# A change to a kernel

A Trainium2 kernel in raw Bass. Each change is traced through the code before it is run; then its result is given, and at the end why.

## The inputs

From the reference program:

~~~python
D_MODEL = 2048
BATCH = 1
SEQ = 256
DEPTH = 1
MIX_WIDTH = D_MODEL
POOL_WIDTH = MIX_WIDTH // 2
POOL_WINDOWS = (2, 4, 8, 16)
POOL_GROUP = POOL_WIDTH // len(POOL_WINDOWS)
ATTN_WIDTH = MIX_WIDTH - POOL_WIDTH
HEAD_DIM = 128
N_HEADS = ATTN_WIDTH // HEAD_DIM
DILATED_PATTERNS = ((128, 1), (512, 4), (2048, 16))
MAX_WINDOW = max(w for w, _ in DILATED_PATTERNS)
Q_BLOCK = 128
IN_WIDTH = POOL_WIDTH + 3 * ATTN_WIDTH
D_FF = 4 * D_MODEL
NORM_EPS = 1e-6
N_MEM = 256
D_MIX = D_MODEL
D_DELTA = D_MIX // 2
D_CONV = D_MIX - D_DELTA
DN_HEADS = 8
DN_HEAD_DIM = D_DELTA // DN_HEADS
DN_CONV_W = 4
DN_CHUNK = 64
CF_CONV_W = 31
XA_HEADS = 4
XA_HEAD_DIM = D_MODEL // XA_HEADS
D_FF_2 = 4 * D_MODEL
EPS = 1e-6
D_IN = 4 * D_DELTA + 2 * DN_HEADS + 2 * D_CONV
_drawn_inputs = setup_inputs
def setup_inputs(seed=0):
    out = dict(first_inputs(seed))
    for name, value in second_inputs(seed + 1).items():
        if name != "x":
            out[name + "_2"] = value
    return out
def setup_inputs(seed=0):
    import zlib
    import numpy as np
    out = dict(_drawn_inputs(seed))
    spreads = {}
    factors = {'norm_mix_g_2': 3.596,
     'dn_norm_g_2': 8.0,
     'cf_dw_b_2': 3.221,
     'cf_ln_g_2': 20.3,
     'cf_ln_b_2': 23.556,
     'norm_xa_g_2': 8.0,
     'norm_mem_g_2': 8.0,
     'norm_mlp_g_2': 12.62,
     'norm_final_g_2': 22.649}
    for name, (base, spread) in spreads.items():
        noise = np.random.default_rng([zlib.crc32(name.encode()), seed]).standard_normal(out[name].shape)
        drawn = base * np.exp(spread * noise) if base else spread * noise
        out[name] = __import__('jax').numpy.asarray(drawn.astype(out[name].dtype))
    for name, factor in factors.items():
        out[name] = (out[name] * factor).astype(out[name].dtype)
    return out
~~~

## The kernel

This version passes the check below. Parts that the changes do not touch are left out, as marked.

~~~python
from contextlib import ExitStack
import numpy as np
import concourse.bass as bass
from concourse import mybir
F32 = mybir.dt.float32
F32R = mybir.dt.float32r
ACT = mybir.ActivationFunctionType
ALU = mybir.AluOpType
AX_X = mybir.AxisListType.X
P = 128
T = 256
TT = T // P
D = 2048
KT = D // P
# ... lines 15 to 18 left out
COLS = 1024
BANK = 512
STEP = 2
NRAW = 5
NSPLIT = 3
AHEAD = 1
UPS = 4
UPT = BANK // P
# ... lines 27 to 40 left out
def shape_constants():
# ... lines 42 to 52 left out
    squares = np.stack([np.asarray(m, np.float32) for m in mats], 1)
# ... lines 54 to 64 left out
    return squares, alibi, np.ascontiguousarray(pool_t, np.float32)
class Own:
    def __init__(self, eng, sem):
        self.eng, self.sem, self.n = eng, sem, 0
    def mark(self, ins):
        self.n += 1
        ins.then_inc(self.sem, 1)
    def wait(self):
        self.eng.wait_ge(self.sem, self.n)
def build(nc, x, mem, vectors, squares, alibi, pool_avg, w_in, pool_w, pool_scale, w_out, w_up, w_down,
          final_g, w_in2, a_log, dt_bias, w_out2, wq, wk, wv, wo, w1, w2, final_g2, out):
    ctx = ExitStack()
    with ctx:
        def sem(name):
            return ctx.enter_context(nc.semaphore(name))
# ... lines 80 to 84 left out
        X = at("residual", [P, TT, D], 0)
        HX = at("stationary", [P, KT, 2, T], 16, F32R)
        HHI, HLO = HX[:, :, 0, :], HX[:, :, 1, :]
        RAW = at("weights_raw", [P, NRAW, STEP, COLS], 48)
        WLO = at("weights_lo", [P, NRAW, STEP, COLS], 48, F32R)
        WHI = at("weights_hi", [P, NSPLIT, STEP, COLS], 88, F32R)
        SQ = at("squares", [P, 11, P], 112)
        VEC = at("vectors", [P, 4, P], 117.5)
        VEC_RAW = at("vectors_raw", [P, 4, P], 121.5 + 84)
# ... lines 94 to 100 left out
        IDENT, TRI, SAME, NEGMASK, ONES = (SQ[:, n, :] for n in range(5))
# ... lines 102 to 177 left out
        BARAW = at("w_ba", [P, KT, NBA], slot(10) + 2)
        BAHI = at("w_ba_hi", [P, KT, NBA], slot(10) + 3, F32R)
        BALO = at("w_ba_lo", [P, KT, NBA], slot(10) + 4, F32R)
# ... lines 181 to 197 left out
        l2r = small("l2r", [P, 2, U16])
        osum = small("osum", [P, U16])
        orst = small("orst", [P, U16])
        KV = at("kv", [P, 4, TT, COLS], slot(1))
        V_0, K_0, K_1, V_1 = (KV[:, n] for n in range(4))
        KXT = at("kx_t", [P, KT, T], slot(8))
        QX = at("qx", [P, TT, D], slot(5))
        QXT = at("qx_t", [P, KT, T], slot(2))
        PX = at("probs", [P, 2, TT, T], slot(7))
        PXT = at("xprobs_t", [P, 2, TT, T], slot(7) + 4)
# ... lines 208 to 214 stand in the diff
        ba_landed = sem("ba_landed")
        gates_landed = sem("gates_landed")
        final_landed = sem("final_landed")
        mem_landed = sem("mem_landed")
        raw_landed = [sem(f"raw_landed{n}") for n in range(NRAW)]
        out_landed = sem("out_landed")
        hi_ready = sem("hi_ready")
        lo_ready = sem("lo_ready")
        w_used = sem("w_used")
        t0_done = sem("t0_done")
        out0 = sem("out0")
        out1 = sem("out1")
        vec_turned = sem("vec_turned")
        zeros_ready = sem("zeros_ready")
        first_landed = sem("first_landed")
        first_hi = sem("first_hi")
        first_lo = sem("first_lo")
# ... lines 232 to 238 left out
        vec_ready = sem("vec_ready")
# ... lines 240 to 243 left out
        ht_hi = sem("ht_hi")
        ht_lo = sem("ht_lo")
# ... lines 246 to 358 left out
        PS = D // (STEP * P)
# ... lines 360 to 362 left out
        HALF_STEPS = 4 * PS + 2 * (HK // STEP)
        UP_PASSES = HALF // BANK
        HALF_PASSES = UP_PASSES + 2
# ... lines 366 to 378 left out
        (H_IN, H_OUT, H_MLP, H_IN2, H_MEM, H_OUT2, H_XQ, H_XO, H_MLP2) = range(9)
        (N_IN, N_ATT, N_POOL, N_MLP, N_F1, N_IN2, N_MEM, N_XQ, N_MLP2, N_F2) = range(NORMS)
        G_IN, G_OUT, G_MLP, G_IN2, G_XQ, G_MEM, G_MLP2, G_F1 = 0, 16, 32, 48, 64, 80, 96, 112
        G_DN = P + CONV * QK_TILES + 3 * HEADS
        def gain(k):
            return VEC[:, k // P, k % P:k % P + 1]
        def rstd_of(n, t):
            return rstd[:, TT * n + t:TT * n + t + 1]
        def tap(j, c):
            return VEC[:, 1, j * QK_TILES + c:j * QK_TILES + c + 1]
        def dw_vec(n, c):
            k = CONV * QK_TILES + n * HEADS + c
            return VEC[:, 1, k:k + 1]
        def dw_tap(j, c):
            k = j * HEADS + c
            return VEC[:, 2 + k // 124, k % 124:k % 124 + 1]
        def blocks(w, j=STEP):
            return w.rearrange("(s j p) n -> s p j n", j=j, p=P)
# ... lines 397 to 404 stand in the diff
                sp.dma_start(RAW[:, s % NRAW], src).then_inc(raw_landed[s % NRAW], 16)
            def load_pass(s0, w, c0, first=0):
# ... lines 407 to 413 stand in the diff
                    sp.wait_ge(w_used, s - NRAW + 1)
                dst = RAW[:, s % NRAW].rearrange("p j (h c) -> p (j h) c", c=BANK)
                sp.dma_start(dst, src).then_inc(raw_landed[s % NRAW], 16)
            def load_mlp(s0, up, down):
                rows = down.rearrange("(h s j p) n -> h s p j n", h=2, j=STEP, p=P)
                for half in range(2):
                    h0 = s0 + half * HALF_STEPS
                    for p in range(UP_PASSES):
                        c0 = half * HALF + p * BANK
                        for k in range(UPS):
                            load_up(h0 + p * UPS + k, blocks(up, KT // UPS)[k, :, :, c0:c0 + BANK])
                    for d in range(2):
                        for k in range(HK // STEP):
                            load(h0 + 4 * PS + d * (HK // STEP) + k, rows[half, k, :, :, d * COLS:(d + 1) * COLS])
            first = blocks(w_in)[0, :, :, IN_COLS[0] * COLS:(IN_COLS[0] + 1) * COLS]
            sp.dma_start(RAW[:, 0, 0], first[:, 0]).then_inc(first_landed, 16)
            sp.dma_start(RAW[:, 0, 1], first[:, 1]).then_inc(raw_landed[0], 16)
            load_x(1)
            for n in range(4):
                for k in range(PS):
                    if (n, k) != (0, 0):
                        load(S_IN + n * PS + k, blocks(w_in)[k, :, :, IN_COLS[n] * COLS:(IN_COLS[n] + 1) * COLS])
# ... lines 436 to 441 stand in the diff
                load_pass(S_OUT + n * PS, w_out, n * COLS, PS // 2)
            load_mlp(S_MLP, w_up, w_down)
            for n in range(6):
                load_pass(S_IN2 + n * PS, w_in2, IN2_COLS[n])
            for n in range(4):
                load_pass(S_KV + n * PS, wk if n < 2 else wv, (n % 2) * COLS)
            for n in range(2):
                load_pass(S_OUT2 + n * PS, w_out2, n * COLS)
            for n in range(2):
                load_pass(S_Q + n * PS, wq, n * COLS)
# ... lines 452 to 454 left out
            for t in range(TT):
                sp.wait_ge(early_final, t + 1)
                sp.dma_start(out[t * P:(t + 1) * P, 0:COLS], X[:, t, 0:COLS]).then_inc(out_landed, 16)
            sp.wait_ge(out_landed, 16 * 2 * TT)
        @block.gpsimd
        def _(pool):
            own = Own(pool, pool_own)
            pool.memset(halves[:], -0.5).then_inc(halves_ready, 1)
            pool.wait_ge(hi_ready, NRAW)
# ... lines 464 to 469 left out
            def root(n, width, power=None, times=None):
                cols = slice(TT * n, TT * n + TT)
                power = halves[:, 0:TT] if power is None else power
                pool.wait_ge(sq_done, TT * (n + 1))
                own.mark(pool.tensor_scalar(ms[:, cols], ss[:, cols], 1.0 / width, EPS, ALU.mult, ALU.add))
                own.wait()
                pool.wait_ge(halves_ready, 2)
                last = pool.tensor_tensor(rstd[:, cols], ms[:, cols], power, ALU.pow)
                if times is not None:
                    own.mark(last)
                    own.wait()
                    last = pool.tensor_tensor(rstd[:, cols], rstd[:, cols], rstd[:, TT * times:TT * times + TT], ALU.mult)
# ... lines 482 to 493 left out
            pool.dma_start(out.rearrange("(t p) d -> p t d", p=P), X[:]).then_inc(parked, 16)
# ... lines 495 to 499 left out
            own.mark(pool.tensor_scalar(l2[:], l2[:], EPS, None, ALU.add))
            own.wait()
            for n in range(2):
                own.mark(pool.tensor_tensor(l2r[:, n, :], l2[:, n, :], halves[:, 0:U16], ALU.pow))
# ... lines 504 to 507 left out
            pool.wait_ge(turned, KT // 2 * (H_MEM + 1))
# ... lines 509 to 515 left out
            own.mark(pool.tensor_scalar(osum[:], osum[:], 1.0 / HD, EPS, ALU.mult, ALU.add))
# ... lines 517 to 519 left out
            pool.dma_start(X[:], out.rearrange("(t p) d -> p t d", p=P)).then_inc(x_back, 16)
# ... lines 521 to 525 left out
            for t in range(TT):
                pool.wait_ge(last_sq, t + 1)
                own.mark(pool.tensor_scalar(ss_part[:, t:t + 1], ss[:, TT * N_F2 + t:TT * N_F2 + t + 1], D * EPS, None, ALU.add))
            for t in range(TT):
                col = slice(TT * N_F2 + t, TT * N_F2 + t + 1)
                part = ss_part[:, t:t + 1]
                own.wait()
                pool.wait_ge(last_sq, TT + 2 * t + 1)
                own.mark(pool.tensor_tensor(part, part, ss_last[:, t, 0:1], ALU.add))
                own.wait()
                pool.wait_ge(last_sq, TT + 2 * t + 2)
                own.mark(pool.tensor_scalar(ms[:, col], ss_last[:, t, 1:2], part, 1.0 / D, ALU.add, ALU.mult))
                own.wait()
# ... lines 539 to 549 stand in the diff
            def turn_tiles(src, first, end, group):
                for k in range(first, end):
                    for t in range(TT):
                        b = 4 * group + (k % (KT // 2)) // 2
                        last = pe.transpose(ps[:, b, (k % 2) * T + t * P:(k % 2) * T + (t + 1) * P], src(k, t), IDENT)
                    if k % 2:
                        last.then_inc(turned, 1)
            def stationary(h, k=KT):
# ... lines 558 to 567 stand in the diff
                before = [n for n in range(p) if GROUPS[n] == group]
                for t, o_free in enumerate((out0, out1)):
                    if t and between:
                        between()
                    if first and before:
                        pe.wait_ge(o_free, before[-1] + 1)
# ... lines 574 to 583 stand in the diff
                            o = ps[:, 4 * group + 2 * t + c, :]
                            pe.matmul(o, xh, WHI[:, slot, j, c * BANK:(c + 1) * BANK], start=first and j == 0, stop=False)
                            pe.matmul(o, xh, WLO[:, low, j, c * BANK:(c + 1) * BANK], start=False, stop=False)
                        for c in range(2):
                            o = ps[:, 4 * group + 2 * t + c, :]
                            mm = pe.matmul(o, xl, WHI[:, slot, j, c * BANK:(c + 1) * BANK], start=False, stop=last and j == STEP - 1)
                    if last and t == 0:
# ... lines 591 to 596 stand in the diff
                    for j in range(STEP):
                        xh = hi[:, k + j, t * P:(t + 1) * P]
                        xl = lo[:, k + j, t * P:(t + 1) * P]
                        pe.matmul(o, xh, WHI[:, slot, j, c * BANK:(c + 1) * BANK], start=False, stop=False)
                        pe.matmul(o, xh, WLO[:, low, j, c * BANK:(c + 1) * BANK], start=False, stop=False)
                        mm = pe.matmul(o, xl, WHI[:, slot, j, c * BANK:(c + 1) * BANK], start=False, stop=j == STEP - 1)
                    mm.then_inc(last_done, 1)
            def gemm_pass(s0, p, during=None, h=None, turn_second=None):
                for k in range(PS):
                    if turn_second and k == 2:
                        pe.wait_ge(ht_lo, KT * h + KT // 2)
# ... lines 608 to 614 stand in the diff
            def first_pass(s0, p, h, src, during=None):
                turn8(src, 0, 1 - GROUPS[p])
                gemm_pass(s0, p, during, h, src)
            def up_step(s, k, p, arriving=None):
                pe.wait_ge(hi_ready, s + 1)
                slot, low, group = s % NSPLIT, s % NRAW, GROUPS[p]
                before = [n for n in range(p) if GROUPS[n] == group]
                nq = KT // UPS
                def both(c, q):
                    col = (q % 2) * BANK + c * P
                    return pe.matmul(ps[:, 4 * group + c, :], WHI[:, slot, q // 2, col:col + P], HX[:, nq * k + q, :, :].rearrange("p a t -> p (a t)"), start=(k, q) == (0, 0), stop=False)
                def low_part(c, q):
                    col = (q % 2) * BANK + c * P
                    return pe.matmul(ps[:, 4 * group + c, 0:T], WLO[:, low, q // 2, col:col + P], HX[:, nq * k + q, 0, :], start=False, stop=(k, q) == (UPS - 1, nq - 1))
                if k < UPS - 1:
                    for q in range(nq):
                        if arriving is not None:
# ... lines 632 to 636 left out
                        if q == 0:
                            pe.wait_ge(lo_ready, s + 1)
                        for c in range(UPT):
                            mm = low_part(c, q)
                else:
                    for n in range(2):
                        for q in range(nq):
                            if arriving is not None and n == 0:
# ... lines 645 to 647 left out
                        if n == 0:
                            pe.wait_ge(lo_ready, s + 1)
                        for q in range(nq):
                            for c in (2 * n, 2 * n + 1):
                                mm = low_part(c, q)
                        if n == 0:
                            mm.then_inc(t0_done, 1)
                mm.then_inc(w_used, 1)
            def mlp(m, s_m, p_m, h, while_last=None):
                pe.wait_ge(ht_lo, KT * h + KT // 2)
                for half in range(2):
                    s0, p0, a0 = s_m + half * HALF_STEPS, p_m + half * HALF_PASSES, 2 * UP_PASSES * m + UP_PASSES * half
                    for p in range(UP_PASSES):
                        for k in range(UPS):
                            if (half, p, k) == (0, 0, 1):
                                left(p0 - 1)
                                turn8(residual, 1, 1)
                            up_step(s0 + p * UPS + k, k, p0 + p, h if (half, p) == (0, 0) else None)
                    for d in range(2):
                        n = HK // STEP
                        if d == 0:
                            pe.wait_ge(at_hi, a0 + UP_PASSES - 1)
                            pe.wait_ge(at_lo, a0 + UP_PASSES - 1)
                        for k in range(n):
                            if d == 0 and k == n - 2:
                                pe.wait_ge(at_hi, a0 + UP_PASSES)
                                pe.wait_ge(at_lo, a0 + UP_PASSES)
                            if while_last and half and d and k == 4:
                                while_last()
                            step(s0 + UP_PASSES * UPS + d * n + k, AHI, ALO, STEP * k, p0 + UP_PASSES + d, k == 0, k == n - 1)
            def keep_busy(n):
                for _ in range(n):
# ... lines 680 to 691 stand in the diff
                    turn8(residual, 1, 1)
            def residual(k, t):
                return X[:, t, k * P:(k + 1) * P]
            def left(p):
                pe.wait_ge(out0, p + 1)
# ... lines 697 to 704 stand in the diff
                    for t in range(TT):
                        last = pe.transpose(ps[:, 4 * group + c // 2, (c % 2) * T + t * P:(c % 2) * T + (t + 1) * P], src(c, t), IDENT)
                last.then_inc(done, 1)
            def during_wk_in(k, j):
                if (k, j) == (2, 0):
                    left(P_IN)
                    turn_rows(lambda h, t: Q_ROWS[:, t, h * HD:(h + 1) * HD], 0, qk_turned)
            def during_wv_in(k, j):
                if (k, j) == (2, 0):
                    left(P_IN + 1)
# ... lines 715 to 720 left out
            def turn_probs(h):
# ... lines 722 to 725 left out
                pe.transpose(ps[:, 2 + s, 0:P], S1[:, s, 0:P], IDENT)
                pe.transpose(ps[:, 2 + s, P:T], S1[:, s, P:T], IDENT)
                pe.transpose(ps[:, 2 + s, T:NS], S1[:, s, T:NS], IDENT).then_inc(probs_turned, 1)
# ... lines 729 to 778 left out
            def during_out_b(k, j):
                if (k, j) == (6, 0):
                    left(P_OUT)
                    turn8(residual, 0, 0)
            pe.wait_ge(ht_lo, KT * H_OUT + KT // 2)
            gemm_pass(S_OUT, P_OUT, during_out_a, H_OUT)
            gemm_pass(S_OUT + PS, P_OUT + 1, during_out_b)
            def turn_for_in2():
                left(P_IN2 - 2)
                turn8(residual, 0, 0)
            mlp(0, S_MLP, P_MLP, H_MLP, turn_for_in2)
            def turn_back(src, group, done):
                for t in range(TT):
                    for c in range(HEADS):
                        last = pe.transpose(ps[:, 4 * group + 2 * t + c // 4, (c % 4) * P:(c % 4 + 1) * P], src[:, c, t * P:(t + 1) * P], IDENT)
# ... lines 794 to 798 left out
            def during_q(k, j):
                if (k, j) == (2, 0):
                    left(P_IN2 - 1)
                    turn8(residual, 1, 1)
                elif (k, j) == (PS - 2, 0):
                    stationary(H_IN2)
                    pe.wait_ge(ba_split, 2)
                    for f in range(KT):
                        o = ps[0:NBA, 4, 0:T]
                        pe.matmul(o, BAHI[:, f, :], HHI[:, f, :], start=f == 0, stop=False)
                        pe.matmul(o, BALO[:, f, :], HHI[:, f, :], start=False, stop=False)
                        last = pe.matmul(o, BAHI[:, f, :], HLO[:, f, :], start=False, stop=f == KT - 1)
                    last.then_inc(ba_done, 1)
                elif (k, j) == (PS - 1, 0):
                    pe.wait_ge(ba_columns, 1)
                    for t in range(TT):
                        last = pe.transpose(ps[:, 5, t * NBA:(t + 1) * NBA], BAT[0:NBA, t * P:(t + 1) * P], IDENT[0:NBA, 0:NBA])
# ... lines 816 to 887 left out
            def during_gb(k, j):
                if (k, j) == (0, 1):
                    pe.wait_ge(gram_ready, 2)
                    pe.wait_ge(level0_ready, 1)
                    for u in range(U16):
                        last = pe.transpose(ps[:, 4 + u // 4, (u % 4) * P:(u % 4 + 1) * P], WL[:, u, :], IDENT)
# ... lines 894 to 905 left out
            def during_wk0(k, j):
                if j:
                    return
                if k == 3:
                    pe.wait_ge(ht_lo, KT * (H_MEM + 1))
# ... lines 911 to 927 left out
            def during_wk1(k, j):
# ... lines 929 to 932 left out
                rows = slice(r, r + CHUNK)
                if k % 2 == 0:
# ... lines 935 to 939 left out
                    other = slice(CHUNK - r, P - r)
                    for h in range(HEADS):
                        tokens = slice(t * P + r, t * P + r + CHUNK)
# ... lines 943 to 979 left out
            def during_out1(k, j):
# ... lines 981 to 986 left out
                elif (k, j) == (6, 0):
                    pe.wait_ge(kx_ready, 2)
                    turn8(residual, 0, 1)
            def during_wq0(k, j):
                if (k, j) == (2, 0):
                    left(P_OUT2 + 1)
                    turn8(residual, 1, 0)
            pe.wait_ge(ht_lo, KT * H_IN2 + KT // 2)
# ... lines 995 to 1012 left out
            pe.wait_ge(ht_lo, KT * H_OUT2 + KT // 2)
            gemm_pass(S_OUT2, P_OUT2, during_out0, H_OUT2)
            gemm_pass(S_OUT2 + PS, P_OUT2 + 1, during_out1)
            pe.wait_ge(ht_lo, KT * H_XQ + KT // 2)
# ... lines 1017 to 1023 left out
            def xturn(h, b0):
                pe.wait_ge(xprobs, h + 1)
                for k in range(TT):
                    for q in range(TT):
                        last = pe.transpose(ps[:, b0 + 2 + h % 2, k * T + q * P:k * T + (q + 1) * P], PX[:, h % 2, q, k * P:(k + 1) * P], IDENT)
# ... lines 1029 to 1072 left out
            def during_wo1(k, j):
                if (k, j) == (6, 0):
                    left(P_O)
                    turn8(residual, 0, 1)
            gemm_pass(S_Q + PS, P_Q + 1, during_wq1)
            pe.wait_ge(ht_lo, KT * H_XO + KT // 2)
# ... lines 1079 to 1082 left out
        def _(act):
            own = Own(act, act_own)
            def split_next(s):
# ... lines 1086 to 1091 left out
                act.activation(WHI[:, s % NSPLIT], RAW[:, s % NRAW], ACT.Copy).then_inc(hi_ready, 1)
# ... lines 1093 to 1095 left out
            def split_turned(h, g, half, group):
                split_tiles(h, g, KT // 2 * half, KT // 2 * (half + 1), group)
            def split_tiles(h, g, first, end, group):
                for k in range(first, end):
                    missing = HEADS // 2 if h > H_OUT2 else 0
                    act.wait_ge(turned, KT // 2 * h + k // 2 + 1 - missing)
                    v = ps[:, 4 * group + (k % 8) // 2, (k % 2) * T:(k % 2 + 1) * T]
                    if g is None:
                        act.activation(HHI[:, k, :], v, ACT.Copy).then_inc(ht_hi, 1)
                    else:
                        act.activation(HHI[:, k, :], v, ACT.Copy, scale=gain(g(k))).then_inc(ht_hi, 1)
            def left(s_end, p, t, dst, func=ACT.Copy, norm=None):
# ... lines 1108 to 1113 left out
                if norm is not None:
# ... lines 1115 to 1117 left out
            def ahead(s0):
                for k in range(AHEAD):
                    split_next(s0 + k)
            def mlp(m, s_m, p_m, norm, h, g_of):
                for half in range(2):
                    s0, p0 = s_m + half * HALF_STEPS, p_m + half * HALF_PASSES
                    a0 = 2 * UP_PASSES * m + UP_PASSES * half
                    def second_part(p):
                        g = 4 * GROUPS[p0 + p]
                        for n in range(2):
                            if n == 0:
                                act.wait_ge(t0_done, p0 + p + 1)
                            else:
                                act.wait_ge(w_used, s0 + (p + 1) * UPS)
# ... lines 1132 to 1137 left out
                    for k in range(AHEAD, HALF_STEPS + AHEAD):
                        split_next(s0 + k)
# ... lines 1140 to 1145 left out
                        elif half == 0 and k == 3:
                            act.wait_ge(out1, p_m)
                            squares_of(X, norm, MLP_JUNK)
                        elif m == 0 and half == 1 and k == HALF_STEPS - HK // STEP + 4:
                            split_turned(H_IN2, lambda k: G_IN2 + k, 0, 0)
                        elif m == 1 and half == 1 and k == HALF_STEPS - HK // STEP + 4:
                            for t, o in enumerate((out0, out1)):
                                act.wait_ge(o, p0 + UP_PASSES + 1)
                                act.activation(LAST[:, t, :], X[:, t, 0:COLS], ACT.Square,
                                               accum_out=ss[:, TT * N_F2 + t:TT * N_F2 + t + 1]).then_inc(last_sq, 1)
            def probs(h):
                s = h % 2
                act.wait_ge(max_ready, h + 1)
                act.activation(S1[:, s, 0:P], S1[:, s, 0:P], ACT.Exp, bias=nmax[:, s, 0:1], accum_out=den[:, h, 0:1])
                act.activation(S1[:, s, P:NS], S1[:, s, P:NS], ACT.Exp, bias=nmax[:, s, 1:2], accum_out=den[:, h, 1:2]).then_inc(probs_ready, 1)
            def turned_probs(h):
                s = h % 2
                act.wait_ge(probs_turned, h + 1)
# ... lines 1164 to 1174 stand in the diff
            act.activation(WHI[:, 0, 1], RAW[:, 0, 1], ACT.Copy).then_inc(hi_ready, 1)
            for n in range(4):
# ... lines 1177 to 1183 stand in the diff
                        for n_x in range(3):
                            act.wait_ge(x_landed[n_x], 32 if n_x == 2 else 16)
                        squares_of(X, N_IN)
                    elif n > 0 and k == 0:
                        left(S_IN + n * PS, P_IN + n - 1, 0, PROJ[:, IN_COLS[n - 1], 0, :], norm=N_IN)
                    elif n in (1, 2) and k == 3:
                        act.wait_ge(qk_turned, n)
                        dst, g = ((QT, 0), (KTT, 4))[n - 1]
                        act.activation(dst[:].rearrange("p h t -> p (h t)"), ps[:, g:g + 4, :].rearrange("p b n -> p (b n)"), ACT.Copy).then_inc((qt_ready, kt_ready)[n - 1], 1)
                    if n == 3 and 2 <= k < 2 + HEADS // 2:
# ... lines 1194 to 1247 left out
            for k in range(AHEAD, PS):
                split_next(S_IN2 + k)
                if k == 1:
                    act.wait_ge(out1, P_IN2)
                    squares_of(X, N_F1, ROWS)
                elif k == 2:
                    split_turned(H_IN2, lambda k: G_IN2 + k, 1, 1)
                elif k == 4:
                    act.wait_ge(x_final, TT)
                    squares_of(X, N_IN2)
# ... lines 1258 to 1357 left out
            for k in range(PS):
# ... lines 1359 to 1361 left out
                if k % 2 == 0:
                    n = k // 2
                    t, rows = n // 2, slice(CHUNK * (n % 2), CHUNK * (n % 2) + CHUNK)
                    other = slice(CHUNK - rows.start, P - rows.start)
# ... lines 1366 to 1393 left out
            for k in range(PS):
# ... lines 1395 to 1401 left out
                elif k == 3:
                    for c in range(HEADS):
# ... lines 1404 to 1407 left out
                        act.activation(HHI[:, HEADS + c, :], CS[:, c, :], ACT.Copy).then_inc(ht_hi, 1)
# ... lines 1409 to 1431 left out
            for n in range(2):
                for k in range(PS):
                    split_next(S_Q + n * PS + k)
                    if (n, k) == (0, 1):
                        act.wait_ge(out1, P_OUT2 + 2)
                        squares_of(X, N_XQ, QX)
# ... lines 1438 to 1471 left out
            def square_last(t, c):
                act.wait_ge(last_added, 2 * t + c + 1)
                act.activation(ps[:, 2 * t + c, :], X[:, t, COLS + c * BANK:COLS + (c + 1) * BANK], ACT.Square,
                               accum_out=ss_last[:, t, c:c + 1]).then_inc(last_sq, 1)
            def scale_early(t):
                act.wait_ge(last_rstd, t + 1)
                act.wait_ge(gained, TT)
                act.activation(X[:, t, 0:COLS], X[:, t, 0:COLS], ACT.Copy, scale=rstd_of(N_F2, t)).then_inc(early_final, 1)
# ... lines 1480 to 1489 left out
        def _(dve):
            own = Own(dve, dve_own)
            def split_next(s):
# ... lines 1493 to 1495 left out
                dve.wait_ge(hi_ready, s + 1)
                dve.tensor_tensor(WLO[:, s % NRAW], RAW[:, s % NRAW], WHI[:, s % NSPLIT].bitcast(F32), ALU.subtract).then_inc(lo_ready, 1)
            def split_turned(h, g, half, group):
                split_tiles(h, g, KT // 2 * half, KT // 2 * (half + 1), group)
            def split_tiles(h, g, first, end, group):
                for k in range(first, end):
                    dve.wait_ge(ht_hi, KT * h + k // 2 * 2 + 2)
                    v = ps[:, 4 * group + (k % 8) // 2, (k % 2) * T:(k % 2 + 1) * T]
                    if g is None:
                        dve.tensor_tensor(HLO[:, k, :], v, HHI[:, k, :].bitcast(F32), ALU.subtract).then_inc(ht_lo, 1)
                    else:
                        dve.scalar_tensor_tensor(HLO[:, k, :], v, gain(g(k)), HHI[:, k, :].bitcast(F32), ALU.mult, ALU.subtract).then_inc(ht_lo, 1)
            def left(s_end, p, dst, norm=None):
                dve.wait_ge(w_used, s_end)
                src = ps[:, 4 * GROUPS[p] + 2:4 * GROUPS[p] + 4, :].rearrange("p b n -> p (b n)")
                if norm is None:
# ... lines 1512 to 1515 left out
            def add_residual(s_end, p, c0):
                for t, o in enumerate((out0, out1)):
# ... lines 1518 to 1522 left out
                    v = X[:, t, c0:c0 + COLS]
                    dve.tensor_tensor(v, ps[:, g:g + 2, :].rearrange("p b n -> p (b n)"), v, ALU.add).then_inc(o, 1)
            def ahead(s0):
                for k in range(AHEAD):
                    split_next(s0 + k)
            def add_scaled(s_end, p, c0, norm):
                dve.wait_ge(rstd_ready, norm + 1)
                for t, o in enumerate((out0, out1)):
# ... lines 1531 to 1535 left out
                    v = X[:, t, c0:c0 + COLS]
# ... lines 1537 to 1540 left out
            def mlp(m, s_m, p_m, norm, h, g_of):
                for half in range(2):
                    s0, p0 = s_m + half * HALF_STEPS, p_m + half * HALF_PASSES
# ... lines 1544 to 1554 left out
                    for k in range(AHEAD, HALF_STEPS + AHEAD):
                        split_next(s0 + k)
# ... lines 1557 to 1561 left out
                            split_turned(h, lambda k: g_of + k, 1, 1)
                        elif k == HALF_STEPS // 2 + HK // STEP:
                            add_scaled(s0 + k, p0 + UP_PASSES, 0, norm)
                        elif m == 0 and half == 1 and k == HALF_STEPS - HK // STEP + 4:
                            split_turned(H_IN2, lambda k: G_IN2 + k, 0, 0)
                        elif m == 1 and half == 1 and k == HALF_STEPS - HK // STEP + 6:
                            dve.wait_ge(final_landed, 32)
                            dve.wait_ge(last_sq, TT)
                            for t in range(TT):
                                dve.tensor_tensor(X[:, t, 0:COLS], X[:, t, 0:COLS], GB[:, 0:COLS], ALU.mult).then_inc(gained, 1)
                        elif k == HALF_STEPS and (m, half) != (1, 1):
# ... lines 1573 to 1579 stand in the diff
            def biased(h):
                s = h % 2
                slope = 2.0 ** (-8.0 * (h + 1) / HEADS)
                own.wait()
                own.mark(dve.scalar_tensor_tensor(BIAS[:], ALIBI[:, 0, :], -slope, ALIBI[:, 1, :], ALU.mult, ALU.add))
                own.wait()
                dve.wait_ge(scored, h + 1)
                if h >= 2:
                    dve.wait_ge(probs_turned, h - 1)
                own.mark(dve.scalar_tensor_tensor(S1[:, s, :], ps[:, s, 0:NS], float(HD) ** -0.5, BIAS[:], ALU.mult, ALU.add))
                own.wait()
                own.mark(dve.tensor_reduce(nmax[:, s, 0:1], S1[:, s, 0:P], AX_X, ALU.max))
                own.mark(dve.tensor_reduce(nmax[:, s, 1:2], S1[:, s, P:NS], AX_X, ALU.max))
                own.wait()
                dve.tensor_scalar(nmax[:, s, :], nmax[:, s, :], -1.0, None, ALU.mult).then_inc(max_ready, 1)
            def weighted(h):
                s = h % 2
                dve.wait_ge(attended, h + 1)
                own.mark(dve.reciprocal(rden[:, s, :], den[:, h, :]))
                own.wait()
                for t in range(TT):
                    last = dve.tensor_scalar(Q_ROWS[:, t, h * HD:(h + 1) * HD], ps[:, 2 + s, t * P:(t + 1) * P], rden[:, s, t:t + 1], None, ALU.mult)
                last.then_inc(y_attn, 1)
            def normalised(n, rows):
                dve.wait_ge(rstd_ready, n + 1)
# ... lines 1605 to 1611 stand in the diff
            dve.tensor_tensor(WLO[:, 0, 1], RAW[:, 0, 1], WHI[:, 0, 1].bitcast(F32), ALU.subtract).then_inc(lo_ready, 1)
            for n in range(4):
# ... lines 1614 to 1622 stand in the diff
                        dve.wait_ge(tables_landed, 48)
                        for h in range(2 * k - 2, 2 * k):
                            biased(h)
                    if n == 3 and 2 <= k < 2 + HEADS // 2:
                        for h in range(2 * k - 4, 2 * k - 2):
                            weighted(h)
                    if (n, k) == (3, 6):
                        normalised(N_ATT, Q_ROWS)
                    elif (n, k) == (3, 7):
                        split_turned(H_OUT, lambda k: G_OUT + k, 0, 0)
# ... lines 1633 to 1653 left out
            def final(n, dst):
                dve.wait_ge(final_landed, 16)
                for t in range(TT):
                    dve.wait_ge(rstd_ready, n + 1)
                    dve.scalar_tensor_tensor(dst[:, t, :], X[:, t, :], rstd_of(n, t), GB[:], ALU.mult, ALU.mult).then_inc(x_final, 1)
# ... lines 1659 to 1662 left out
            def conv4_tap(n, j):
# ... lines 1664 to 1667 left out
                for c in range(HEADS):
# ... lines 1669 to 1675 left out
                    if j < CONV - 1:
                        own.mark(last)
# ... lines 1678 to 1704 left out
            def softplus_gate():
                dve.wait_ge(spe_ready, 1)
                own.mark(dve.tensor_scalar(sp_z[:], sp_e[:], 2.0, None, ALU.add))
                own.wait()
                own.mark(dve.reciprocal(sp_z[:], sp_z[:]))
                own.wait()
                own.mark(dve.tensor_tensor(sp_z[:], sp_z[:], sp_e[:], ALU.mult))
                own.wait()
                own.mark(dve.tensor_tensor(sp_q[:], sp_z[:], sp_z[:], ALU.mult))
                own.wait()
                own.mark(dve.tensor_scalar(sp_p[:], sp_q[:], 1.0 / (2 * LOG_TERMS - 1), None, ALU.mult))
                for n in range(LOG_TERMS - 2, 0, -1):
                    own.wait()
                    own.mark(dve.scalar_tensor_tensor(sp_p[:], sp_p[:], 1.0 / (2 * n + 1), sp_q[:], ALU.add, ALU.mult))
                own.wait()
                own.mark(dve.scalar_tensor_tensor(sp_p[:], sp_p[:], 1.0, sp_z[:], ALU.add, ALU.mult))
                own.mark(dve.tensor_scalar(adt[:], adt[:], 0.0, None, ALU.max))
                own.wait()
                own.mark(dve.scalar_tensor_tensor(sp_p[:], sp_p[:], 2.0, adt[:], ALU.mult, ALU.add))
# ... lines 1724 to 1728 left out
            eye = IDENT.unsqueeze(1).broadcast_to([P, U16, P])
            high_units = ps[:, 4:8, :].rearrange("p b (u c) -> p (b u) c", c=P)
            def mask(lv):
                return SQ[:, 5 + lv, :].unsqueeze(1).broadcast_to([P, U16, P])
            for k in range(AHEAD, PS):
# ... lines 1734 to 1736 left out
                elif k == 3:
                    dve.wait_ge(turned, KT // 2 * (H_IN2 + 1))
                    final(N_F1, X)
# ... lines 1740 to 1748 left out
            for k in range(PS):
                split_next(S_IN2 + PS + k)
                if k == 0:
# ... lines 1752 to 1754 left out
                    own.mark(dve.tensor_tensor(adt[:], ba[:, :, HEADS:NBA], dtb[:].unsqueeze(1).broadcast_to([P, TT, HEADS]), ALU.add))
# ... lines 1756 to 1792 left out
            for k in range(PS):
# ... lines 1794 to 1803 left out
                elif k == 3:
                    for u in range(U16):
                        last = dve.tensor_scalar(DIAG[:, u, :], IDENT, gcs[:, u // HEADS, u % HEADS:u % HEADS + 1], None, ALU.mult)
# ... lines 1807 to 1811 left out
                elif k == 5:
                    dve.wait_ge(rows_ready, 1)
                    dve.wait_ge(sq_landed, 16)
                    own.mark(dve.tensor_tensor(DEC[:], high_units, gcs[:].rearrange("p t h -> p (t h)").unsqueeze(2).broadcast_to([P, U16, P]), ALU.subtract))
# ... lines 1816 to 1860 left out
            for k in range(PS):
# ... lines 1862 to 1866 left out
                rows = slice(r, r + CHUNK)
# ... lines 1868 to 1871 left out
                else:
# ... lines 1873 to 1876 left out
                    if r:
                        dve.wait_ge(qs_ready, n + 1)
                        own.mark(dve.tensor_tensor(O[:, t], O[:, t], eg[:, t, :].unsqueeze(2).broadcast_to([P, HEADS, HD]), ALU.mult))
# ... lines 1880 to 1895 left out
            for k in range(PS):
# ... lines 1897 to 1906 left out
                elif k == 2:
# ... lines 1908 to 1910 left out
                    for t in range(TT):
                        last = dve.tensor_scalar(LN_DIAG[:, t, :], IDENT, LN_RSTD[:, t:t + 1], None, ALU.mult)
# ... lines 1913 to 1917 left out
                elif k == 3:
                    for c in range(HEADS):
                        dve.wait_ge(ht_hi, KT * H_OUT2 + HEADS + c + 1)
                        dve.tensor_tensor(HLO[:, HEADS + c, :], CS[:, c, :], HHI[:, HEADS + c, :].bitcast(F32), ALU.subtract).then_inc(ht_lo, 1)
# ... lines 1922 to 1929 left out
            def xmaxima(h, b0):
# ... lines 1931 to 1934 left out
                own.mark(dve.tensor_reduce(nmax[:, s, :], ps[:, b0 + s, :].rearrange("p (q k) -> p q k", q=TT), AX_X, ALU.max))
                own.wait()
                dve.tensor_scalar(nmax[:, s, :], nmax[:, s, :], -float(XHD) ** -0.5, None, ALU.mult).then_inc(xmax, 1)
            def xweighted(h, b0):
                s = h % 2
                dve.wait_ge(xatt, h + 1)
                own.mark(dve.reciprocal(rden[:, s, :], den[:, h, :]))
# ... lines 1942 to 1979 left out
            def add_last(t, c):
                dve.wait_ge(last_done, 2 * t + c + 1)
                v = X[:, t, COLS + c * BANK:COLS + (c + 1) * BANK]
                dve.scalar_tensor_tensor(v, ps[:, 4 * GROUPS[-1] + 2 * t + c, :], rstd_of(N_MLP2, t), v, ALU.mult, ALU.add).then_inc(last_added, 1)
            def gain_last(t):
                dve.wait_ge(last_added, 2 * t + 2)
                dve.tensor_tensor(LAST[:, t, :], X[:, t, COLS:D], GB[:, COLS:D], ALU.mult).then_inc(gained, 1)
# ... lines 1987 to 1998 left out
def kernel(**inputs):
# ... lines 2000 to 2009 left out
    vectors = _np.stack([
# ... lines 2011 to 2014 left out
    squares, alibi, pool_avg = shape_constants()
    feeds = {
        "x": a["x"][0], "mem": a["mem_2"][0], "vectors": vectors, "squares": squares, "alibi": alibi, "pool_avg": pool_avg,
# ... lines 2018 to 2033 left out
~~~

## The check

Each version is built for the chip and then run in the instruction-level simulator with its race detector on. The run must end, and the outputs must be finite and agree with the reference within bounds. A version can fail by a data race, a semaphore race, a deadlock, NaN or inf, wrong values, a read of memory that it has not written, or a refusal by the build. The simulator fills memory that was never written with NaN and refuses most reads of bytes that still belong to an earlier tile.

## Change 1, to the kernel above

~~~diff
--- before.py
+++ after.py
@@ -208,7 +208,7 @@
         ps = ctx.enter_context(nc.psum_tensor("ps", [P, 8, BANK], F32))
         x_landed = [sem(f"x_landed{n}") for n in range(3)]
         vec_landed = sem("vec_landed")
-        ident_landed = sem("ident_landed")
+        gains_landed = sem("gains_landed")
         sq_landed = sem("sq_landed")
         tables_landed = sem("tables_landed")
         pools_landed = sem("pools_landed")
@@ -397,8 +397,8 @@
         block = ctx.enter_context(nc.Block())
         @block.sync
         def _(sp):
-            sp.dma_start(VEC_RAW[:], vectors.rearrange("n r c -> r n c")).then_inc(vec_landed, 16)
-            sp.dma_start(SQ[:, 0, :], squares[:, 0, :]).then_inc(ident_landed, 16)
+            sp.dma_start(SQ[:, 0, :], squares[:, 0, :]).then_inc(gains_landed, 16)
+            sp.dma_start(VEC_RAW[:, 0, :], vectors[0]).then_inc(gains_landed, 16)
             def load(s, src):
                 if s >= NRAW:
                     sp.wait_ge(w_used, s - NRAW + 1)
@@ -407,7 +407,7 @@
                 for k in range(PS):
                     load(s0 + k, blocks(w)[(first + k) % PS, :, :, c0:c0 + COLS])
             def load_x(n):
-                cols = slice(n * BANK, (n + 1) * BANK)
+                cols = slice(T if n == 1 else n * BANK, (n + 1) * BANK)
                 sp.dma_start(X[:, :, cols], x.rearrange("(t p) d -> p t d", p=P)[:, :, cols]).then_inc(x_landed[min(n, 2)], 16)
             def load_up(s, src):
                 if s >= NRAW:
@@ -436,6 +436,8 @@
                     if (n, k) == (0, 1):
                         load_x(2)
                         load_x(3)
+                    elif (n, k) == (0, 2):
+                        sp.dma_start(VEC_RAW[:, 1:, :], vectors[1:].rearrange("n r c -> r n c")).then_inc(vec_landed, 16)
                     elif (n, k) == (0, NRAW - 1):
                         sp.dma_start(SQ[:, 1:, :], squares[:, 1:, :]).then_inc(sq_landed, 16)
             for n in range(2):
@@ -539,11 +541,13 @@
                 pool.tensor_tensor(rstd[:, col], ms[:, col], halves[:, 0:1], ALU.pow).then_inc(last_rstd, 1)
         @block.tensor
         def _(pe):
+            def gains_turn():
+                pe.wait_ge(gains_landed, 32)
+                pe.transpose(ps[:, 0, 0:P], VEC_RAW[:, 0, :], IDENT).then_inc(vec_turned, 1)
             def vec_turn():
                 pe.wait_ge(vec_landed, 16)
-                pe.wait_ge(ident_landed, 16)
-                for n in range(4):
-                    last = pe.transpose(ps[:, 0, n * P:(n + 1) * P], VEC_RAW[:, n, :], IDENT)
+                for n in range(1, 4):
+                    last = pe.transpose(ps[:, 7, n * P:(n + 1) * P], VEC_RAW[:, n, :], IDENT)
                 last.then_inc(vec_turned, 1)
             def turn8(src, half, group):
                 turn_tiles(src, KT // 2 * half, KT // 2 * (half + 1), group)
@@ -558,10 +562,7 @@
                 pe.wait_ge(ht_hi, KT * h + k)
                 pe.wait_ge(ht_lo, KT * h + k)
             def step(s, hi, lo, k, p, first, last, between=None):
-                if s == 0:
-                    pe.wait_ge(first_hi, 1)
-                    pe.wait_ge(first_lo, 1)
-                else:
+                if s > 0:
                     pe.wait_ge(hi_ready, s + 1)
                     pe.wait_ge(lo_ready, s + 1)
                 slot, low, group = s % NSPLIT, s % NRAW, GROUPS[p]
@@ -574,10 +575,10 @@
                     if s == S_END - 1:
                         last_quarters(hi, lo, k, slot, low, group, t)
                         continue
+                    if s == 0:
+                        mm = first_half(t)
+                        continue
                     for j in range(STEP):
-                        if (s, t, j) == (0, 0, 1):
-                            pe.wait_ge(hi_ready, 1)
-                            pe.wait_ge(lo_ready, 1)
                         xh = hi[:, k + j, t * P:(t + 1) * P]
                         xl = lo[:, k + j, t * P:(t + 1) * P]
                         for c in range(2):
@@ -591,6 +592,24 @@
                         mm.then_inc(t0_done, 1)
                 if s < S_END - 1:
                     mm.then_inc(w_used, 1)
+            def first_half(t):
+                for j in range(STEP):
+                    xh = HHI[:, j, t * P:(t + 1) * P]
+                    xl = HLO[:, j, t * P:(t + 1) * P]
+                    if t == 0:
+                        pe.wait_ge(ht_hi, j + 1)
+                        pe.wait_ge((first_hi, hi_ready)[j], 1)
+                    for c in range(2):
+                        pe.matmul(ps[:, 2 * t + c, :], xh, WHI[:, 0, j, c * BANK:(c + 1) * BANK], start=j == 0, stop=False)
+                    if t == 0:
+                        pe.wait_ge(ht_lo, j + 1)
+                    for c in range(2):
+                        pe.matmul(ps[:, 2 * t + c, :], xl, WHI[:, 0, j, c * BANK:(c + 1) * BANK], start=False, stop=False)
+                    if t == 0:
+                        pe.wait_ge((first_lo, lo_ready)[j], 1)
+                    for c in range(2):
+                        mm = pe.matmul(ps[:, 2 * t + c, :], xh, WLO[:, 0, j, c * BANK:(c + 1) * BANK], start=False, stop=False)
+                return mm
             def last_quarters(hi, lo, k, slot, low, group, t):
                 for c in range(2):
                     o = ps[:, 4 * group + 2 * t + c, :]
@@ -608,7 +627,7 @@
                         turn8(turn_second, 1, 1 - GROUPS[p])
                     if during:
                         during(k, 0)
-                    if h is not None:
+                    if h is not None and s0 + k > 0:
                         stationary(h, STEP * (k + 1))
                     step(s0 + k, HHI, HLO, STEP * k, p, k == 0, k == PS - 1,
                          between=(lambda k=k: during(k, 1)) if during else None)
@@ -680,12 +699,17 @@
                     pe.matmul(ps[:, 7, 0:T], ZEROS[:, 0:P], ZEROS[:], start=True, stop=True)
             pe.wait_ge(zeros_ready, 1)
             keep_busy(3)
-            vec_turn()
+            gains_turn()
             keep_busy(1)
             def during_wq_in(k, j):
-                if (k, j) == (1, 0):
+                if (k, j) == (0, 1):
                     pe.wait_ge(x_landed[1], 16)
-                    turn_tiles(residual, 4, 8, 1)
+                    turn_tiles(residual, STEP, 8, 1)
+                elif (k, j) == (6, 0):
+                    pe.wait_ge(ht_lo, KT * H_IN + KT)
+                    vec_turn()
+                elif (k, j) == (7, 1):
+                    pe.wait_ge(vec_ready, 2)
                 elif (k, j) == (2, 0):
                     pe.wait_ge(x_landed[2], 32)
                     pe.wait_ge(ht_lo, KT * H_IN + KT // 2)
@@ -697,8 +721,7 @@
                 pe.wait_ge(out1, p + 1)
             pe.wait_ge(x_landed[0], 16)
             turn_tiles(residual, 0, 4, 1)
-            keep_busy(4)
-            pe.wait_ge(vec_ready, 1)
+            keep_busy(2)
             gemm_pass(S_IN, P_IN, during_wq_in, H_IN)
             def turn_rows(src, group, done):
                 for c in range(HEADS):
@@ -1164,11 +1187,11 @@
                 if h >= 2:
                     act.wait_ge(attended, h - 1)
                 act.activation(PT1[:, s, :], ps[:, 2 + s, 0:NS], ACT.Copy).then_inc(pt_ready, 1)
-            act.dma_start(X[:, :, 0:BANK], x.rearrange("(t p) d -> p t d", p=P)[:, :, 0:BANK]).then_inc(x_landed[0], 16)
+            act.dma_start(X[:, :, 0:T], x.rearrange("(t p) d -> p t d", p=P)[:, :, 0:T]).then_inc(x_landed[0], 16)
             act.wait_ge(halves_ready, 1)
             act.activation(table_warm[:], halves[:, 0:1], ACT.Copy)
             act.wait_ge(vec_ready, 1)
-            split_tiles(H_IN, lambda k: G_IN + k, 0, 4, 1)
+            split_tiles(H_IN, lambda k: G_IN + k, 0, STEP, 1)
             act.wait_ge(first_landed, 16)
             act.activation(WHI[:, 0, 0], RAW[:, 0, 0], ACT.Copy).then_inc(first_hi, 1)
             act.wait_ge(raw_landed[0], 16)
@@ -1177,7 +1200,7 @@
                 for k in range(PS):
                     split_next(S_IN + n * PS + k)
                     if (n, k) == (0, 0):
-                        split_tiles(H_IN, lambda k: G_IN + k, 4, 8, 1)
+                        split_tiles(H_IN, lambda k: G_IN + k, STEP, 8, 1)
                     elif (n, k) == (0, 2):
                         split_turned(H_IN, lambda k: G_IN + k, 1, 1)
                     elif (n, k) == (0, 3):
@@ -1573,7 +1596,7 @@
                             add_scaled(s0 + k, p0 + UP_PASSES + 1, COLS, norm)
             dve.memset(ZEROS[:], 0.0).then_inc(zeros_ready, 1)
             dve.wait_ge(vec_turned, 1)
-            own.mark(dve.tensor_copy(VEC[:].rearrange("p n c -> p (n c)"), ps[:, 0, :]))
+            own.mark(dve.tensor_copy(VEC[:, 0, :], ps[:, 0, 0:P]))
             own.wait()
             dve.tensor_tensor(VEC[:, 0, G_IN2:G_IN2 + KT], VEC[:, 0, G_IN2:G_IN2 + KT], VEC[:, 0, G_F1:G_F1 + KT], ALU.mult).then_inc(vec_ready, 1)
             dve.wait_ge(vec_ready, 1)
@@ -1605,7 +1628,7 @@
                 for t in range(TT):
                     last = dve.tensor_scalar(rows[:, t, :], rows[:, t, :], rstd_of(n, t), None, ALU.mult)
                 last.then_inc(y_ready, 1)
-            split_tiles(H_IN, lambda k: G_IN + k, 0, 4, 1)
+            split_tiles(H_IN, lambda k: G_IN + k, 0, STEP, 1)
             dve.wait_ge(first_hi, 1)
             dve.tensor_tensor(WLO[:, 0, 0], RAW[:, 0, 0], WHI[:, 0, 0].bitcast(F32), ALU.subtract).then_inc(first_lo, 1)
             dve.wait_ge(hi_ready, 1)
@@ -1614,9 +1637,12 @@
                 for k in range(PS):
                     split_next(S_IN + n * PS + k)
                     if (n, k) == (0, 0):
-                        split_tiles(H_IN, lambda k: G_IN + k, 4, 8, 1)
+                        split_tiles(H_IN, lambda k: G_IN + k, STEP, 8, 1)
                     elif (n, k) == (0, 2):
                         split_turned(H_IN, lambda k: G_IN + k, 1, 1)
+                    elif (n, k) == (0, 5):
+                        dve.wait_ge(vec_turned, 2)
+                        dve.tensor_copy(VEC[:, 1:, :].rearrange("p n c -> p (n c)"), ps[:, 7, P:BANK]).then_inc(vec_ready, 1)
                     elif n > 0 and k == 0:
                         left(S_IN + n * PS, P_IN + n - 1, PROJ[:, IN_COLS[n - 1], 1, :], N_IN)
                     if n == 3 and 1 <= k < 1 + HEADS // 2:
~~~

### Trace

**Step 1. The hunks, in order.**
- `ident_landed` becomes `gains_landed`.
- SP now loads `SQ[:, 0, :]` and `VEC_RAW[:, 0, :]`, both on `gains_landed`.
- `load_x(1)` now covers columns `T` to 1024, instead of 512 to 1024.
- SP loads `VEC_RAW[:, 1:, :]` after weight step 2, on `vec_landed`.
- PE: `gains_turn` writes bank 0, columns 0 to 127. `vec_turn` writes bank 7, columns 128 to 511.
- `step` hands s = 0 to `first_half`, which has its own waits. `gemm_pass` skips `stationary` for s = 0.
- `during_wq_in`: (0,1) turns tiles `STEP` to 8, (6,0) calls `vec_turn`, (7,1) waits for `vec_ready` 2.
- PE preamble: `keep_busy(2)`, and the `vec_ready` wait is removed.
- ACT loads `X[:, :, 0:T]` and splits tiles 0 to `STEP`, then `STEP` to 8.
- DVE copies only `VEC[:, 0, :]` first and the other rows at (0,5). Its splits change like those of ACT.

**Step 2. Gains loading.** Both DMAs add 16 to `gains_landed`, and the only wait is `pe.wait_ge(gains_landed, 32)`, the full sum. The Trainium skill's DMA page warns about intermediate values when two DMAs share a semaphore; 32 can be met only when both have landed completely. The transpose reads `VEC_RAW[:, 0, :]` and `IDENT`, which is `SQ[:, 0, :]`. Both are covered.

**Step 3. First gain copy.** `gains_turn` writes `ps[:, 0, 0:P]` and raises `vec_turned` to 1. DVE waits for 1 and copies exactly those 128 columns into `VEC[:, 0, :]`. The gain product uses row-0 columns from `G_IN2` = 48 and `G_F1` = 112 up to 127, all inside that row. `vec_ready` becomes 1. PE dropped its own `vec_ready` wait before writing bank 0, but `first_half` waits for `ht_hi` 1, and ACT raises that only after `act.wait_ge(vec_ready, 1)`. The DVE read of bank 0 therefore precedes the first matmul there.

**Step 4. The new X split against its readers.** ACT's DMA writes X columns 0 to 255 for both t and signals `x_landed[0]`. SP's `load_x(1)` evaluates `slice(T if n == 1 else n * BANK, (n + 1) * BANK)` = 256 to 1024 and signals `x_landed[1]`. Do the PE transposes wait for the right one? The preamble reads:

`pe.wait_ge(x_landed[0], 16)`
`turn_tiles(residual, 0, 4, 1)`

The second line is unchanged context. By hand, with `residual(k, t)` = `X[:, t, k * P:(k + 1) * P]`:
- k = 0: columns 0 to 127, landed.
- k = 1: columns 128 to 255, landed. `turned` goes to 1.
- k = 2: columns 256 to 383, written by `load_x(1)`.
- k = 3: columns 384 to 511, likewise. `turned` goes to 2.

Earlier PE waits are `zeros_ready` and `gains_landed`. `gains_landed` covers two DMAs that SP issues before `load_x(1)`, which says nothing about a later one. The first `pe.wait_ge(x_landed[1], 16)` stands in `during_wq_in` at (0,1), inside `gemm_pass`, after these transposes. No printed wait orders the SP DMA write of X columns 256 to 511 against the PE read. That is an unordered write and read of SBUF.

**Step 5. Could a left-out line order it?** The two preamble lines and everything from `keep_busy(3)` to them are printed, apart from the lines of `during_wq_in` and helper bodies that run later or only define functions. `x_landed[0]` is incremented by ACT's DMA alone, since SP's loads for n = 1, 2, 3 use indices 1, 2, 2. The suspicion stands.

**Step 6. The second turn of tiles 2 and 3.** At (0,1), `turn_tiles(residual, STEP, 8, 1)` runs k = 2 to 7. Tiles 2 and 3 go again to bank `4 + (k % 8) // 2` = 5. `turned` then goes 3, 4, 5, while `KT // 2 * h + k // 2 + 1` arithmetic expects 4 for the first half. ACT's `split_tiles(..., STEP, 8, 1)` at (0,0) waits for `turned` ≥ 2 at k = 2, already met by the premature turn. ACT may therefore read bank 5 while PE rewrites it in (0,1): a PSUM bank conflict as well. At k = 6 ACT waits for 4, which now arrives when tile 5 is done, so bank 7 can be read before tiles 6 and 7 are written. Later `turned` waits are likewise one early. These are further faults from the same mismatch.

**Step 7. `first_half`.** For j = 0, t = 0 it waits `ht_hi` 1 and `first_hi` 1, then `ht_lo` 1, then `first_lo` 1. For j = 1 it waits `ht_hi` 2, `hi_ready` 1, `ht_lo` 2 and `lo_ready` 1. For t = 1 the same data are already covered. Each bank `2 * t + c` gets `start` only on its first matmul at j = 0, and the later five accumulate. The three products match the general loop. `w_used` still comes from `mm` after the loop over t, and `first_half` returns its last matmul.

**Step 8. Late vector rows.** At (6,0) PE waits for `ht_lo` 16, so DVE has finished all turned tiles, and each DVE split followed ACT's through `ht_hi`; bank 7 is free. `vec_turned` becomes 2. DVE at (0,5) has already passed `split_next(5)`, which serves step 6, after the calls that PE needs for steps up to 5, so no cycle appears there. DVE reads `ps[:, 7, P:BANK]`, 384 columns into 3 × 128, and raises `vec_ready` to 2. PE waits for that at (7,1), before later writes of group 1. `VEC_RAW[:, 1:, :]` is covered by `vec_landed` 16, a single DMA.

**Step 9. Weighing.** The gains, `first_half` and late-vector changes close. The X split does not: PE reads X columns 256 to 511 after `x_landed[0]` only, while SP's DMA writes them under `x_landed[1]`. The absence of ordering holds on every schedule. If the DMA is late the read would also meet unfilled memory, which depends on timing and ranks below. The bank 5 conflict and shifted `turned` counts come after it. The forecast is that the race detector reports a data race on X.

Verdict before the run: it fails with a data race (chance of passing: 3 in 100).

### Result

The version failed with a data race.

~~~text
RaceCondition: Single-core race (core 0)
READ(residual_49) without proper synchronization with prior op WRITE(residual_49) that updates x_landed1 to 16, but this READ only waited on x_landed1 >= 0. The prior op is SDMA packets on HWDGE queue of SP (qSPDynamicHW) engines 0,1,2,3,4,5,6,7,8,9,10,11,12,13,14,15 (#4 on engine 0).
Prior Instruction I-161 :  SP DMACopy out=[dt.float32@residual_49_set+256:[[4096, 128], [2048, 2], [1, 768]]] in=[dt.float32@in_x_set+256:[[2048, 128], [262144, 2], [1, 768]]] queue=qSPDynamicHW mode=Copy oob_is_err=True cce_op=AluOpType.bypass single_packet=False ant_dge_precooked=True  update:S[x_landed1]+=16
Current Instruction I-1157 :  PE Matmult out=[dt.float32@ps_set+2560:[[4096, 128], [1, 128]]] in=[dt.float32@squares_54_set:[[1408, 128], [1, 128]], dt.float32@residual_49_set+256:[[4096, 128], [1, 128]]] start_tensor_calc=True stop_tensor_calc=True is_transpose=True tile_size=(128, 128) tile_position=(0, 0) 
~~~

## Trying a fix

Step 4 found it: I-161 is `load_x(1)`, whose 768 columns start at 256, and I-1157 is the PE transpose of tile 2 at +256 into bank 5 (ps+2560). The preamble must stop at `STEP`, which also removes step 6's double turn.

~~~diff
--- before.py
+++ after.py
@@ -721,5 +721,5 @@
                 pe.wait_ge(out1, p + 1)
             pe.wait_ge(x_landed[0], 16)
-            turn_tiles(residual, 0, 4, 1)
+            turn_tiles(residual, 0, STEP, 1)
             keep_busy(2)
             gemm_pass(S_IN, P_IN, during_wq_in, H_IN)
~~~

Tiles 0 and 1 need columns 0 to 255 only, under `x_landed[0]`; tiles 2 to 7 follow `x_landed[1]`. `turned` goes 1, then 2, 3, 4, as both splits expect, and `first_half` at t = 0 needs tiles 0 and 1 alone, so no cycle appears. The risk left is the late vector load: a left-out early reader of rows 1 to 3, or a buffer that shares the bytes of `VEC_RAW`, was hidden so far. Chance of passing: 84 in 100.

The patched version passed the check.

The run reports no race on X in the simulator, and the `turned` counts 1, then 2, 3, 4 follow from the code; the patched version was not run on a chip. The left-out reader and shared buffer that the forecast weighed raised no fault. The patch cures the fault and gives up no part of the change. A wait for `x_landed[1]` in the preamble would order the reads but leave the second turn of tiles 2 and 3. No run tested the other hunks alone.

## Why change 1 failed

The rule comes from the DMA page of the Trainium skill: a reader may rely on a DMA's data after the full increment of that DMA's own completion semaphore, and here nothing else that PE had waited for covered `load_x(1)`. Before the change, ACT's load filled X columns 0 to 511 under `x_landed[0]`, so the wait in the preamble covered all four tiles that it turned.

A chip would be exposed too: PE could transpose stale bytes if SP's DMA is late. Not run.

The trace in hindsight. The forecast was right, and by the real cause. Step 4 decided it: it listed columns 256 to 383 and 384 to 511 as written by `load_x(1)` but read after `x_landed[0]`. Step 5 ruled out another increment of `x_landed[0]`.

The count in step 6 holds: in the failing version `turned` reaches 2, then 3, 4 and 5. The early counts and the bank 5 overlap named there stayed unreported, since the run stopped at X. The patched version has neither.

Its passing run agrees with steps 2, 3, 7 and 8, which closed the gains load, `first_half` and the late vector rows, though only in the simulator.

To carry over. When a load is split so that columns move to another semaphore, list the columns that each existing reader touches and match them to the semaphores it waits on, directly or through another engine's wait, unchanged calls such as a preamble's tile range included.
